# A change to a kernel

A Trainium2 kernel in Tile for eight cores. Each change is traced through the code before it is run; then its result is given, and at the end why.

## The inputs

From the reference program:

~~~python
D_MODEL = 1024
BATCH = 1
SEQ = 2048
DEPTH = 1
D_MIX = D_MODEL
HG_WIDTH = D_MIX // 2
HG_HEAD_DIM = 128
HG_HEADS = HG_WIDTH // HG_HEAD_DIM
HG_CHUNK = 64
SW_WIDTH = D_MIX - HG_WIDTH
SW_HEAD_DIM = 64
SW_Q_HEADS = SW_WIDTH // SW_HEAD_DIM
SW_KV_HEADS = SW_Q_HEADS // 4
SW_KV_WIDTH = SW_KV_HEADS * SW_HEAD_DIM
WINDOW = 128
ROPE_THETA = 500000.0
ROPE_DIM = SW_HEAD_DIM // 4
DN_ALPHA = (2.0 * DEPTH) ** 0.25
DN_BETA = (8.0 * DEPTH) ** -0.25
LN_EPS = 1e-5
RMS_EPS = 1e-6
IN_SIZES = (HG_WIDTH, HG_WIDTH, HG_WIDTH, HG_WIDTH, SW_WIDTH, SW_KV_WIDTH, SW_KV_WIDTH, SW_WIDTH)
IN_WIDTH = sum(IN_SIZES)
IN_SPLITS = tuple(int(s) for s in np.cumsum(IN_SIZES)[:-1])
kernel_name = "hybrid_hgrn2_swa_sink_deepnorm"
_first_inputs = setup_float32
_narrow_inputs = setup_float32
~~~

The reference program's inputs, by name, type and shape, before any split over the cores:

~~~text
x: bfloat16 [1, 2048, 1024]
w_in: bfloat16 [1, 1024, 3328]
lb_logits: bfloat16 [2, 512]
hg_norm_w: bfloat16 [1, 512]
sinks: bfloat16 [1, 8]
w_out: bfloat16 [1, 1024, 1024]
ln_g: bfloat16 [1, 1024]
ln_b: bfloat16 [1, 1024]
~~~

## The kernel

This version passes the check below. Parts that the changes do not touch are left out, as marked.

~~~python
import math
import ml_dtypes
import numpy as np
import concourse.bass as bass
import concourse.tile as tile
from concourse import mybir
from concourse.libnrt import get_dma_mask_from_physical, logical_to_physical_core_id
ACT = mybir.ActivationFunctionType
ALU = mybir.AluOpType
AX = mybir.AxisListType
ENG = mybir.EngineType
F32 = mybir.dt.float32
BF16 = mybir.dt.bfloat16
GROUP = [list(range(8))]
SEQ = 2048
TOK = 256
ALPHA = 2.0 ** 0.25
LN_EPS = 1e-5
RMS_EPS = 1e-6
NEG = -1.0e30
C_HQ, C_HF, C_HI, C_HG, C_AQ, C_AK, C_AG = 0, 512, 1024, 1536, 2048, 2560, 2816
SCHEDULE = (
    "hf; kv 1; tanh 1; tanh 0; kv 0; ln 1; q 1; kvc 0; scan 1; kvc 1; ln 0; q 0; rkv 1; qc 1; "
    "mid 1; halo; lc1; rq 1; eq 1; hi 1; ek 1; scan 0; qc 0; rq 0; qT_t 1; vt 1 a; ends; hq "
    "0; mid 0; esm; qT_c 1 a; kt 1; ek 0; rkv 0; eq 0; kt 0; kT_t 1; hq 1; sq 0; kT_c 1 v; "
    "ka; halo_in; decay; sc 1 1; sq 1; qt 0; qT_t 0; max 1 3; kT_t 0; sc 1 0; kT_c 0 a; hi 0; "
    "qT_c 0 v; exp 1 3; qt 1; max 1 2; qm; at 0; ktok_t; at_c 0; at 1; vt 0 v; ktok_c a; ag "
    "0; at_m 0; max 1 0; at_c 1; exp 1 2; at_m 1; max 1 1; st; exp 1 0; sc 0 1; pack; p_t 1 "
    "1; exp 1 1; den 1; ag 1; max 0 1; x1; p_c 1 1 a; max 0 3; des 1; exp 0 1; run; ms; hg 1; "
    "sag 1; sag 0; sc 0 0; ms_c v; x2; shg 1; p_t 1 0; max 0 2; exp 0 3; hg 0; p_c 1 0 v; rl "
    "1; max 0 0; gr 1; exp 0 2; pv 1; gw 1; ho 1; oa 1; exp 0 0; den 0; p_t 0 1; rms 1; p_t 0 "
    "0; p_c 0 1 v; ho 0; p_c 0 0 v; mix_t 1 1; res 1; des 0; shg 0; og 1; pv 0; mix_c 1 1 v; "
    "mix_t 1 0; rl 0; op 1 1 0; mix_c 1 0 v; rms 0; gr 0; gw 0; op 1 0 0; oa 0; op 1 1 1; bn "
    "1 0; op 1 0 1; og 0; mix_t 0 1; bn 1 1; res 0; mix_c 0 1 a; mix_t 0 0; aggr 1; op 0 1 1; "
    "rs 1; tt 1; mix_c 0 0 a; nb 1; yt 1; zn 1 a; op 0 1 0; zg 1; op 0 0 0; y 1; op 0 0 1; bn "
    "0 0; bn 0 1; aggr 0; rs 0; tt 0; nb 0; yt 0; zn 0 v; zg 0; y 0 "
)
def input_shard_spec():
    return {"x": (None, ("core_a", "core_b", "hbm"), None)}
def _tables(nc):
    ident = np.eye(128, dtype=ml_dtypes.bfloat16)
    pos = np.arange(SEQ, dtype=np.float32)
    inv = (500000.0 ** (-np.arange(0, 16, 2, dtype=np.float32) / 16)).astype(np.float32)
    ang = pos[:, None] * inv[None, :]
    c, s = np.cos(ang), np.sin(ang)
    rope = np.concatenate([c, c, -s, s], axis=1).astype(np.float32)
    t = np.arange(128)[:, None]
    j = np.arange(256)[None, :]
    band = (j > t) & (j <= t + 128)
# ... lines 50 to 53 left out
        nc.inline_tensor(ident, name="t_ident"),
# ... lines 55 to 57 left out
def kernel(tc: tile.TileContext, ins: dict, outs: list) -> None:
# ... lines 59 to 64 left out
    ) as wp, tc.psum_pool(name="psum", bufs=1) as pp:
        def bank():
            return pp.tile([128, 512], F32, name="bank", tag="bank", bufs=6)
        def trp():
            return pp.tile([128, 8, 128], BF16, name="tr", tag="tr", bufs=2)
        def wt(name, shape, dt, tag=None, bufs=1):
            return wp.tile(shape, dt, name=name, tag=tag or name, bufs=bufs)
        ident = cp.tile([128, 128], BF16, name="ident")
        nc.scalar.dma_start(out=ident[:], in_=t_ident[:, :])
        xt = cp.tile([128, 2, 1024], BF16, name="xt")
        for b in range(2):
            nc.sync.dma_start(out=xt[:, b, :], in_=x[b * 128 : b * 128 + 128, :])
        lbr = cp.tile([8, 128], BF16, name="lbr")
# ... lines 78 to 80 left out
        def bcast_load(eng, name, ap, n, late=None):
            t = cp.tile([128, n], BF16, name=name)
            d = eng.dma_start(out=t[:], in_=ap.broadcast_to([128, n]))
            if late is not None:
                late.append(d)
            return t
        def load_w(name, col, width, splits=1, late=None, columns=False):
            t = (
                cp.tile([128, 8, width], BF16, name=name, tag="w8", bufs=6)
                if width == 512
                else cp.tile([128, 8, width], BF16, name=name)
# ... lines 92 to 108 left out
        nw = bcast_load(nc.sync, "nw", ins["hg_norm_w"][0:1, :], 512, late=loads)
        w_hg = load_w("w_hg", C_HG, 512, 2, late=loads)
        w_ag = load_w("w_ag", C_AG, 512, 2, late=loads)
        wo = cp.tile([128, 8, 1024], BF16, name="wo")
        wo_loads = [
            nc.sync.dma_start(
                out=wo[:, i * 4 : i * 4 + 4, :],
                in_=w_out[i * 512 : i * 512 + 512, :].rearrange("(k p) n -> p k n", p=128),
            )
            for i in (1, 0)
        ]
        last_loads = wo_loads[1:]
        lng = bcast_load(nc.sync, "lng", ins["ln_g"][0:1, :], 1024, late=last_loads)
        lnb = bcast_load(nc.sync, "lnb", ins["ln_b"][0:1, :], 1024, late=last_loads)
        def loads_after(which, ins_, why):
            for w in which:
                tc.add_manual_dep(
                    w.ins,
                    ins_.ins.name,
                    mybir.DependencyInfo(
                        mybir.DependencyClass.Sync, mybir.DependencyReason.DATA
                    ),
                    reason=why,
                )
        zeros = cp.tile([128, 1], F32, name="zeros")
        reps = cp.tile([128, 1], F32, name="reps")
        leps = cp.tile([128, 1], F32, name="leps")
        G = wt("G", [128, 2, 513], F32)
        pid_g = nc.gpsimd.partition_id()
        pid_v = nc.vector.partition_id()
        rope = cp.tile([128, 2, 32], F32, name="rope")
        nc.gpsimd.dma_start(
            out=rope[:],
            in_=t_rope[bass.ds(pid_g * TOK, TOK), :].rearrange("(b p) c -> p b c", p=128),
        )
        mask = cp.tile([128, 2, 256], F32, name="mask")
        mask_load = nc.gpsimd.dma_start(
            out=mask[:].rearrange("p b c -> p (b c)"),
            in_=t_masks[bass.ds(pid_g, 1), :, :].rearrange("o p c -> (o p) c"),
        )
        nc.gpsimd.memset(zeros[:], 0.0)
        nc.gpsimd.memset(reps[:], RMS_EPS)
        nc.gpsimd.memset(leps[:], LN_EPS / ALPHA**2)
        lalpha = cp.tile([128, 1], F32, name="lalpha")
        nc.gpsimd.memset(lalpha[:], -math.log(ALPHA))
        nc.gpsimd.memset(G[:, :, 0:1], 0.0)
        causal = cp.tile([128, 128], BF16, name="causal")
        nc.gpsimd.memset(causal[:], 1.0)
        nc.gpsimd.affine_select(
            out=causal[:], in_=causal[:], pattern=[[1, 128]], compare_op=ALU.is_ge,
            fill=0.0, base=0, channel_multiplier=-1,
        )
        at = wt("at", [128, 8, 128], BF16)
        nc.gpsimd.memset(at[:], 0.0)
        send1 = wt("send1", [128, 8, 66], BF16)
        recv1 = wt("recv1", [128, 8, 66], BF16)
        send2 = wt("send2", [128, 8, 64], BF16)
        sin = wt("sin", [128, 8, 64], BF16)
        dcy = wt("dcy", [128, 8], F32)
        nc.gpsimd.memset(send2[:, 0, :], 0.0)
        nsink = cp.tile([128, 8], F32, name="nsink")
        with tc.manual_schedule(engines={ENG.PE, ENG.Activation, ENG.DVE}):
            warm = wt("warm", [128, 512], BF16)
            nc.vector.memset(warm[:], 0.0)
            pw = bank()
            for _ in range(6):
                nc.tensor.matmul(pw[:], warm[:, 0:128], warm[:], start=True, stop=True)
            xT = cp.tile([128, 8, 256], BF16, name="xT")
            def transpose_x(b, copy, copy2):
                ps = trp()
                for k in range(8):
                    nc.tensor.transpose(ps[:, k, :], xt[:, b, k * 128 : k * 128 + 128], ident[:])
                copy(xT[:, 0:4, b * 128 : b * 128 + 128], ps[:, 0:4, :])
                copy2(xT[:, 4:8, b * 128 : b * 128 + 128], ps[:, 4:8, :])
            def proj_feat(w, half):
                ps = bank()
                for i in range(2):
                    c = (half * 2 + i) * 128
                    for k in range(8):
                        nc.tensor.matmul(
                            ps[:, i * 256 : i * 256 + 256],
                            w[:, k, c : c + 128],
                            xT[:, k, :],
                            start=k == 0,
                            stop=k == 7,
                        )
                return ps
            def proj_tok(w, b, width=512):
                ps = bank()
                for k in range(8):
                    nc.tensor.matmul(
                        ps[:, 0:width],
                        xT[:, k, b * 128 : b * 128 + 128],
                        w[:, k, :],
                        start=k == 0,
                        stop=k == 7,
                    )
                return ps
            nc.scalar.preload_act_table_set("silu_and_others")
            transpose_x(0, nc.vector.tensor_copy, nc.scalar.copy)
            transpose_x(1, nc.vector.tensor_copy, nc.scalar.copy)
            lbp = pp.tile([128, 8], BF16, name="lbp", tag="tr", bufs=2)
            nc.tensor.transpose(lbp[:], lbr[:], ident[0:8, 0:8])
            lbs = wt("lbs", [128, 8], F32)
            nc.vector.tensor_copy(lbs[:], lbp[:])
            lbd = wt("lbd", [128, 4], F32)
            nc.vector.tensor_tensor(lbd[:], lbs[:, 0:4], lbs[:, 4:8], ALU.subtract)
            lbt = wt("lbt", [128, 4], F32)
            nc.scalar.activation(lbt[:], lbd[:], ACT.Tanh, scale=0.5)
            c0 = wt("c0", [128, 4], F32)
            c1 = wt("c1", [128, 4], F32)
            lc1 = wt("lc1", [128, 4], F32)
            nc.vector.tensor_scalar(c0[:], lbt[:], 0.25, 0.75, ALU.mult, ALU.add)
            nc.vector.tensor_scalar(c1[:], lbt[:], -0.25, 0.25, ALU.mult, ALU.add)
# ... lines 223 to 258 left out
            T = {}
            ops = {}
            ENGINE_COPY = {"v": nc.vector.tensor_copy, "a": nc.scalar.copy}
            SILU, LNEXP = "silu_and_others", "natural_log_exp_and_others"
            table = [SILU]
            def op(f):
                ops[f.__name__.rstrip("_")] = f
                return f
            def act(out_, in_, func, **kw):
                want = {ACT.Silu: SILU, ACT.Ln: LNEXP, ACT.Exp: LNEXP}.get(func)
                if want and table[0] != want:
                    nc.scalar.preload_act_table_set(want)
                    table[0] = want
                return nc.scalar.activation(out_, in_, func, **kw)
            def half(a):
                return slice(a * 2, a * 2 + 2)
            def flat(ap):
                return ap.rearrange("p h t -> p (h t)")
            @op
            def hf():
                ps = [bank(), bank()]
                for k in range(8):
# ... lines 281 to 289 left out
            @op
            def tanh(a):
                t = act(flat(thf[:, half(a), :]), T["hf"][a][:], ACT.Tanh, scale=0.5)
                if "mask" not in T:
                    T["mask"] = True
                    loads_after([mask_load], t, "the projections' weights go first")
            @op
            def lc1_():
                act(lc1[:], c1[:], ACT.Ln)
            @op
            def ln(a):
                for h in (a * 2, a * 2 + 1):
                    act(
                        lf[:, h, :], thf[:, h, :], ACT.Ln,
                        scale=c1[:, h : h + 1], bias=c0[:, h : h + 1],
                    )
            @op
            def scan(a):
                nc.vector.tensor_tensor_scan(
                    G[:, a, 1:513],
                    flat(lf[:, half(a), :]),
                    zeros[:].broadcast_to([128, 512]),
                    0.0,
                    ALU.add,
                    ALU.add,
                )
            @op
            def mid(a):
                Gb = G[:, a, 1:513].rearrange("p (u t) -> p u t", t=128)
                nc.vector.tensor_tensor(
                    lf[:, half(a), :].rearrange("p h (b t) -> p (h b) t", b=2),
                    Gb,
                    Gb[:, :, 63:64].broadcast_to([128, 4, 128]),
                    ALU.subtract,
                )
            @op
            def ends():
                Gu = G[:, :, 1:513].rearrange("p a (u t) -> p a u t", t=128)
                Gs = G[:, :, 0:512].rearrange("p a (u t) -> p a u t", t=128)
                sma = sm[:].rearrange("p i (a u) -> p i a u", a=2)
                nc.vector.tensor_tensor(sma[:, 0], Gu[:, :, :, 63], Gs[:, :, :, 0], ALU.subtract)
                nc.vector.tensor_tensor(
                    sma[:, 1], Gu[:, :, :, 127], Gu[:, :, :, 63], ALU.subtract
                )
            @op
            def ek_(a):
                for h in (a * 2, a * 2 + 1):
                    act(ek[:, h, :], lf[:, h, :], ACT.Exp, scale=-1.0, bias=lc1[:, h : h + 1])
            @op
            def esm_():
                act(esm[:], sm[:], ACT.Exp)
            @op
            def kt_(a):
                nc.vector.scalar_tensor_tensor(
                    kt[:, half(a), :], thf[:, half(a), :], 1.0, ek[:, half(a), :],
                    ALU.subtract, ALU.mult, reverse0=True,
                )
            @op
            def ka_():
                nc.vector.tensor_tensor(me[:], esv[:, 0, :, 1], esv[:, 1, :, 0], ALU.mult)
                for h in range(4):
                    nc.vector.tensor_scalar(
                        ka[:, h, :], kt[:, h, 0:128], me[:, h : h + 1], None, ALU.mult
                    )
            @op
            def decay():
                nc.vector.tensor_tensor(mem[:, 1, :], me[:], esv[:, 0, :, 0], ALU.mult)
                dt_ = wt("dt_", [128, 4], F32)
                nc.vector.tensor_tensor(dt_[:], mem[:, 1, :], esv[:, 1, :, 1], ALU.mult)
                db = dt_[:].unsqueeze(2).broadcast_to([128, 4, 2])
                nc.vector.tensor_copy(s1v[:, :, :, 64], db)
                nc.vector.tensor_tensor(s1v[:, :, :, 65], db, s1v[:, :, :, 64], ALU.subtract)
            @op
            def eq_(a):
                act(eq[:, half(a), :], lf[:, half(a), :], ACT.Exp)
            @op
            def hq(a):
                T["hq", a] = proj_feat(w_hq, a)
            @op
            def sq(a):
                act(flat(sq_[:, half(a), :]), T["hq", a][:], ACT.Silu)
            @op
            def qt_(a):
                nc.vector.tensor_tensor(
                    qt[:, half(a), :], sq_[:, half(a), :], eq[:, half(a), :], ALU.mult
                )
            @op
            def qm_():
                for h in range(4):
                    for b in range(2):
                        m = mem[:, 1, h : h + 1] if b else esv[:, 0, h, 0:1]
                        nc.vector.tensor_scalar(
                            qm[:, h, b, :], qt[:, h, b * 128 : b * 128 + 128], m, None, ALU.mult
                        )
            @op
            def ktok_t():
                ps = T["ktok"] = trp()
                for h in range(4):
                    nc.tensor.transpose(ps[:, h, :], ka[:, h, :], ident[:])
                    nc.tensor.transpose(ps[:, 4 + h, :], kt[:, h, 128:256], ident[:])
            @op
            def ktok_c(e):
                ENGINE_COPY[e](ktok[:], T["ktok"][:])
            @op
            def hi(b):
                T["hi", b] = proj_tok(w_hi, b)
            @op
            def vt_(b, e):
                ENGINE_COPY[e](vt[:, b, :], T["hi", b][:])
            @op
            def st():
                ps = T["st"] = bank()
                for h in range(4):
                    hs = slice(h * 128, h * 128 + 128)
                    nc.tensor.matmul(ps[:, hs], ktok[:, h, :], vt[:, 0, hs], start=True, stop=False)
                    nc.tensor.matmul(
                        ps[:, hs], ktok[:, 4 + h, :], vt[:, 1, hs], start=False, stop=True
                    )
            @op
            def pack():
                last = nc.vector.tensor_tensor(
                    s1v[:, :, :, 0:64],
                    T["st"][:].rearrange("p (h c v) -> p h c v", h=4, c=2),
                    esv[:, 1, :, 1:2].unsqueeze(3).broadcast_to([128, 4, 2, 64]),
                    ALU.mult,
                )
                loads_after(wo_loads[:1], last, "the state exchange goes first")
            def exchange(dst, src, stream, **how):
                with tc.collective(
                    replica_groups=GROUP, shared_outs=[dst[:]], sems=1, stream=stream
                ) as cc:
                    inc = cc.remote_dma_broadcast_einops(
                        dst[:], src[:], remote_sem=cc.sems[0], **how
                    )
                    cc.wait_inc(cc.sems[0], inc, acquire=[dst[:]])
            @op
            def halo():
                exchange(kve, kvl, "halo", repeat="R p f -> S p R f")
            @op
            def x1():
                exchange(recv1, send1, "state", rearrange="R p S f -> S p R f")
            @op
            def x2():
                exchange(sin, send2, "state", rearrange="R p S f -> S p R f")
            @op
            def run():
                nc.vector.tensor_tensor(dcy[:], recv1[:, :, 64], recv1[:, :, 65], ALU.add)
                run = wt("run", [128, 7, 64], F32)
# ... lines 438 to 446 left out
            def ms_():
                ps = T["ms"] = bank()
                for h in range(4):
                    hs = slice(h * 128, h * 128 + 128)
                    nc.tensor.matmul(ps[:, hs], ktok[:, h, :], vt[:, 0, hs], start=True, stop=True)
            @op
            def ms_c(e):
                ENGINE_COPY[e](ms[:], T["ms"][:])
            @op
# ... lines 456 to 466 left out
            @op
            def at_c(b):
                pav = T["at", b][:].rearrange("p (h t) -> p h t", h=4)
                for c in range(2):
                    nc.scalar.copy(
                        at[c * 64 : c * 64 + 64, b * 4 : b * 4 + 4, c * 64 : 128],
                        pav[c * 64 : c * 64 + 64, :, c * 64 : 128],
                    )
            @op
            def at_m(b):
                ab = at[:, b * 4 : b * 4 + 4, :]
                nc.vector.tensor_tensor(
                    ab, ab, causal[:].unsqueeze(1).broadcast_to([128, 4, 128]), ALU.mult
                )
            def rope_apply(src, b, nh, scale):
                cs = rope[:, b, 0:16].unsqueeze(1).broadcast_to([128, nh, 16])
                s0 = rope[:, b, 16:24].unsqueeze(1).broadcast_to([128, nh, 8])
# ... lines 484 to 496 left out
            @op
            def kv(b):
                T["kv", b] = proj_tok(w_kv, b, 256)
            @op
            def kvc(b):
                ps = T["kv", b]
                nc.scalar.copy(vals[b + 1], ps[:, 128:256])
                kview = ps[:, 0:128].rearrange("p (h d) -> p h d", d=64)
                dst = keys[b + 1].rearrange("p (h d) -> p h d", d=64)
                nc.scalar.copy(dst[:, :, 16:64], kview[:, :, 16:64])
            @op
            def rkv(b):
                kview = T["kv", b][:, 0:128].rearrange("p (h d) -> p h d", d=64)
                dst = keys[b + 1].rearrange("p (h d) -> p h d", d=64)
                ra, rb = rope_apply(kview, b, 2, 1.0)
                last = nc.vector.tensor_tensor(dst[:, :, 0:16], ra[:], rb[:], ALU.add)
                if b == 1:
                    loads_after(loads, last, "the halo exchange goes first")
            @op
            def q(b):
                T["q", b] = proj_tok(w_aq, b)
            @op
            def qc(b):
                q4 = T["q", b][:].rearrange("p (k j d) -> p k j d", k=2, d=64)
                dst = qr[:, b, :].rearrange("p (j k d) -> p k j d", k=2, d=64)
                for kv in range(2):
                    nc.scalar.mul(dst[:, kv, :, 16:64], q4[:, kv, :, 16:64], 0.125)
            @op
            def rq(b):
                dst = qr[:, b, :].rearrange("p (j k d) -> p k j d", k=2, d=64)
                ra, rb = rope_apply(T["q", b][:].rearrange("p (h d) -> p h d", d=64), b, 8, 0.125)
                for kv in range(2):
                    s = slice(kv * 4, kv * 4 + 4)
                    nc.vector.tensor_tensor(
                        dst[:, kv, :, 0:16], ra[:, s, :], rb[:, s, :], ALU.add
                    )
            @op
            def qT_t(b):
                ps = T["qT", b] = trp()
                for j in range(4):
                    nc.tensor.transpose(ps[:, j, :], qr[:, b, j * 128 : j * 128 + 128], ident[:])
            @op
            def qT_c(b, e):
                ENGINE_COPY[e](qT[:, b], T["qT", b][:, 0:4, :])
            KT = {1: (1, 2), 0: (0, 1)}
            @op
            def kT_t(part):
                ps = T["kT", part] = trp()
                b0, n = KT[part]
                for b in range(b0, b0 + n):
                    nc.tensor.transpose(ps[:, b, :], keys[b], ident[:])
            @op
            def kT_c(part, e):
                b0, n = KT[part]
                ENGINE_COPY[e](
                    kT[:, b0 * 128 : (b0 + n) * 128],
                    T["kT", part][:, b0 : b0 + n, :].rearrange("p b t -> p (b t)"),
                )
            @op
            def halo_in():
                halo = kve[:, bass.ds((pid_v + 7) % 8, 1), :].rearrange("p o f -> p (o f)")
                nc.vector.tensor_copy(kr[:, 0, :], halo[:, 0:128])
                nc.vector.tensor_copy(va[:, 0, :], halo[:, 128:256])
            @op
            def sc(b, j):
                pair = (j, j + 2)
                for i in pair:
# ... lines 564 to 588 left out
            @op
            def exp(b, i):
                v = T["sc", b, i]
                for k in range(2):
                    u = 2 * i + k
                    act(
                        pr[b][:, u, :], v[:, k, :], ACT.Exp, scale=-1.0,
                        bias=negm[b][:, u : u + 1], accum_out=den[b][:, u : u + 1],
                    )
            @op
            def den_(b):
                es = T["es", b] = wt("es", [128, 8], F32, "es", 2)
                nc.vector.tensor_tensor(es[:], negm[b][:], nsink[:], ALU.subtract)
            @op
            def des(b):
                act(T["es", b][:], T["es", b][:], ACT.Exp)
            @op
            def rl_(b):
                es = T["es", b]
                nc.vector.tensor_tensor(es[:], es[:], den[b][:], ALU.add)
                nc.vector.reciprocal(rl[b][:], es[:])
            @op
            def gr_(b):
                nc.gpsimd.tensor_tensor(
                    gr[:, b, :].rearrange("p (h d) -> p h d", d=64),
                    ga[:, b, :].rearrange("p (h d) -> p h d", d=64),
                    rl[b][:].unsqueeze(2).broadcast_to([128, 8, 64]),
                    ALU.mult,
                )
            @op
            def p_t(b, h):
                ps = T["pt", b, h] = trp()
                for i in range(4):
# ... lines 622 to 627 left out
            @op
            def p_c(b, h, e):
                ENGINE_COPY[e](
                    pT[b][:, h * 4 : h * 4 + 4].rearrange("p u k t -> p (u k t)"),
                    T["pt", b, h][:].rearrange("p u t -> p (u t)"),
                )
            @op
            def pv(b):
                po = T["pv", b] = bank()
                for u in range(8):
# ... lines 638 to 645 left out
            @op
            def oa(b):
                o = T["mix", b, 1] = wt("oa", [128, 512], BF16, "oa", 2)
                nc.vector.scalar_tensor_tensor(
                    o[:], T["pv", b][:], 1.0 / ALPHA, gr[:, b, :], ALU.mult, ALU.mult
                )
            @op
            def hg(b):
                T["hg", b] = proj_tok(w_hg, b)
            @op
            def shg(b):
                act(gh[:, b, :], T["hg", b][:], ACT.Silu)
            @op
            def ag(b):
                T["ag", b] = proj_tok(w_ag, b)
            @op
            def sag(b):
                act(ga[:, b, :], T["ag", b][:], ACT.Silu)
            @op
            def gw(b):
                nc.vector.tensor_tensor(gh[:, b, :], gh[:, b, :], nw[:], ALU.mult)
            @op
            def ho(b):
                po = T["ho", b] = bank()
                for h in range(4):
# ... lines 671 to 678 left out
                    nc.tensor.matmul(
                        po[:, hs], qm[:, h, b, :],
                        sin[:, h * 2 : h * 2 + 2, :].rearrange("p c v -> p (c v)"),
                        start=False, stop=True,
                    )
            @op
            def rms(b):
                ss = T["ss", b] = wt("ss", [128, 4], F32, "ss", 2)
                sq = wt("sq", [128, 512], BF16, "sq", 1)
                for h in range(4):
                    hs = slice(h * 128, h * 128 + 128)
                    act(sq[:, hs], T["ho", b][:, hs], ACT.Square, accum_out=ss[:, h : h + 1])
                act(ss[:], ss[:], ACT.Ln, scale=1.0 / 128, bias=reps[:])
                act(ss[:], ss[:], ACT.Exp, scale=-0.5, bias=lalpha[:])
            @op
            def og(b):
                o = T["mix", b, 0] = wt("og", [128, 512], BF16, "og", 2)
                for h in range(4):
                    hs = slice(h * 128, h * 128 + 128)
                    nc.vector.scalar_tensor_tensor(
                        o[:, hs], T["ho", b][:, hs], T["ss", b][:, h : h + 1], gh[:, b, hs],
                        ALU.mult, ALU.mult,
                    )
            @op
            def mix_t(b, part):
                o = T["mix", b, part]
                ps = T["mixp", b, part] = trp()
                for c in range(4):
                    nc.tensor.transpose(ps[:, c, :], o[:, c * 128 : c * 128 + 128], ident[:])
            @op
            def mix_c(b, part, e):
                ENGINE_COPY[e](
                    mixT[:, part * 4 : part * 4 + 4, b * 128 : b * 128 + 128],
                    T["mixp", b, part][:, 0:4, :],
                )
            @op
            def res(b):
                pz = T["z", b] = [bank(), bank()]
                for k in range(8):
                    nc.tensor.matmul(
                        pz[k // 4][:, (k % 4) * 128 : (k % 4) * 128 + 128],
                        xT[:, k, b * 128 : b * 128 + 128],
                        ident[:],
                        start=k % 4 == 0,
                        stop=False,
                    )
            @op
            def op_(b, part, n):
                last = ("seen", b, n) in T
                T["seen", b, n] = True
                for i in range(4):
                    nc.tensor.matmul(
                        T["z", b][n][:],
                        mixT[:, part * 4 + i, b * 128 : b * 128 + 128],
                        wo[:, part * 4 + i, n * 512 : n * 512 + 512],
                        start=False,
                        stop=last and i == 3,
                    )
            @op
            def bn(b, n):
                if ("bs", b) not in T:
                    T["bs", b] = wt("bs", [128, 2, 6], F32, "bs", 2)
                nc.vector.bn_stats(T["bs", b][:, n, :], T["z", b][n][:])
            @op
            def aggr(b):
                mv = T["mv", b] = wt("mv", [128, 2], F32, "mv", 2)
                nc.vector.bn_aggr(mv[:], T["bs", b][:].rearrange("p n s -> p (n s)"))
            @op
            def rs(b):
                r = T["rs", b] = wt("rs", [128, 2], F32, "rs", 2)
                act(r[:, 0:1], T["mv", b][:, 1:2], ACT.Ln, bias=leps[:])
                act(r[:, 0:1], r[:, 0:1], ACT.Exp, scale=-0.5)
            @op
            def nb(b):
                r = T["rs", b]
                nc.vector.scalar_tensor_tensor(
                    r[:, 1:2], T["mv", b][:, 0:1], -1.0, r[:, 0:1], ALU.mult, ALU.mult
                )
            ys = {}
            def y_of(b):
                if b not in ys:
                    ys[b] = wt(f"y{b}", [128, 1024], BF16)
                return ys[b]
            @op
            def tt(b):
                o = T["tt", b] = wt("tt", [128, 512], BF16, "tt", 2)
                nc.vector.scalar_tensor_tensor(
                    o[:], T["z", b][0][:], T["mv", b][:, 0:1], lng[:, 0:512],
                    ALU.subtract, ALU.mult,
                )
            @op
            def yt(b):
                nc.vector.scalar_tensor_tensor(
                    y_of(b)[:, 0:512], T["tt", b][:], T["rs", b][:, 0:1], lnb[:, 0:512],
                    ALU.mult, ALU.add,
                )
            @op
            def zn(b, e):
                r = T["rs", b]
                o = T["zn", b] = wt("zn", [128, 512], BF16, "zn", 2)
                if e == "a":
                    act(o[:], T["z", b][1][:], ACT.Identity, scale=r[:, 0:1], bias=r[:, 1:2])
                else:
                    nc.vector.tensor_scalar(
                        o[:], T["z", b][1][:], r[:, 0:1], r[:, 1:2], ALU.mult, ALU.add
                    )
            @op
            def zg(b):
                o = T["zn", b]
                nc.vector.tensor_tensor(o[:], o[:], lng[:, 512:1024], ALU.mult)
            @op
            def y(b):
                nc.vector.tensor_tensor(
                    y_of(b)[:, 512:1024], T["zn", b][:], lnb[:, 512:1024], ALU.add
                )
            nc.vector.tensor_scalar(nsink[:], sinks[:], -1.0, None, ALU.mult)
            for step in SCHEDULE.split(";"):
                name, *args = step.split()
                i0 = nc.get_next_instruction_name()
                ops[name](*(a if a in "av" else int(a) for a in args))
                print("OPMAP", step.strip(), "|", i0, nc.get_next_instruction_name())
        land = [
            [cp.tile([128, n, 1024], BF16, name=f"land{b}{n}", tag="w8", bufs=6) for n in (3, 4)]
            for b in range(2)
        ]
        lands = [t[:] for pair in land for t in pair]
        ov = out[0].rearrange("(r b p) d -> p b r d", b=2, p=128)
        halves = [(b, n) for b in (1, 0) for n in range(2)]
        with tc.collective(
            replica_groups=GROUP, shared_outs=lands, sems=8, stream="gather"
        ) as cc:
            def sem(b, n, far):
                return cc.sems[b * 4 + n * 2 + far]
            for arm in tc.SwitchCoreId(engines=[ENG.Pool, ENG.SP], n=128):
                rank = arm.logical % 8
                base = arm.logical - rank
                root = logical_to_physical_core_id(base)
                if rank == 0:
                    cc.wait_entry_barrier(synchronizes=lands)
                    for b, n in halves:
                        ns = slice(n * 512, n * 512 + 512)
                        nc.sync.dma_start(out=ov[:, b, 0, ns], in_=ys[b][:, ns])
                        for far, rs_ in ((0, range(1, 4)), (1, range(4, 8))):
                            tot = 0
                            for r in rs_:
                                src = logical_to_physical_core_id(base + r)
                                tot += bin(get_dma_mask_from_physical(src, root)).count("1")
                            cc.wait_inc(
                                sem(b, n, far), tot, acquire=[land[b][far][:, :, ns]]
                            )
                            nc.sync.dma_start(
                                out=ov[:, b, rs_[0] : rs_[-1] + 1, ns],
                                in_=land[b][far][:, :, ns],
                            )
                else:
                    far = int(rank >= 4)
                    for b, n in halves:
                        ns = slice(n * 512, n * 512 + 512)
                        cc.remote_dma(
                            land[b][far][:, rank - 4 if far else rank - 1, ns],
                            ys[b][:, ns],
                            remote_sem=sem(b, n, far),
                            pid=root % 8,
                            routing_id=arm.pa.rid,
                            dma_engine_mask=get_dma_mask_from_physical(arm.pa.phys, root),
                        )
~~~

## The check

Each version is built for the chip and then run in the instruction-level simulator with its race detector on. The run must end, and the outputs must be finite and agree with the reference within bounds. A version can fail by a data race, a semaphore race, a deadlock, NaN or inf, wrong values, a read of memory that it has not written, or a refusal by the build. The simulator fills memory that was never written with NaN and refuses most reads of bytes that still belong to an earlier tile. Tile gives a tile its slot at its first write; tiles of one tag take their slots in the order in which the code first writes them, while other ready work may be reordered; a deadlock over slots is found when the kernel is built.

## Change 1, to the kernel above

~~~diff
--- before.py
+++ after.py
@@ -20,20 +20,23 @@
 NEG = -1.0e30
 C_HQ, C_HF, C_HI, C_HG, C_AQ, C_AK, C_AG = 0, 512, 1024, 1536, 2048, 2560, 2816
 SCHEDULE = (
-    "hf; kv 1; tanh 1; tanh 0; kv 0; ln 1; q 1; kvc 0; scan 1; kvc 1; ln 0; q 0; rkv 1; qc 1; "
-    "mid 1; halo; lc1; rq 1; eq 1; hi 1; ek 1; scan 0; qc 0; rq 0; qT_t 1; vt 1 a; ends; hq "
-    "0; mid 0; esm; qT_c 1 a; kt 1; ek 0; rkv 0; eq 0; kt 0; kT_t 1; hq 1; sq 0; kT_c 1 v; "
-    "ka; halo_in; decay; sc 1 1; sq 1; qt 0; qT_t 0; max 1 3; kT_t 0; sc 1 0; kT_c 0 a; hi 0; "
-    "qT_c 0 v; exp 1 3; qt 1; max 1 2; qm; at 0; ktok_t; at_c 0; at 1; vt 0 v; ktok_c a; ag "
-    "0; at_m 0; max 1 0; at_c 1; exp 1 2; at_m 1; max 1 1; st; exp 1 0; sc 0 1; pack; p_t 1 "
-    "1; exp 1 1; den 1; ag 1; max 0 1; x1; p_c 1 1 a; max 0 3; des 1; exp 0 1; run; ms; hg 1; "
-    "sag 1; sag 0; sc 0 0; ms_c v; x2; shg 1; p_t 1 0; max 0 2; exp 0 3; hg 0; p_c 1 0 v; rl "
-    "1; max 0 0; gr 1; exp 0 2; pv 1; gw 1; ho 1; oa 1; exp 0 0; den 0; p_t 0 1; rms 1; p_t 0 "
-    "0; p_c 0 1 v; ho 0; p_c 0 0 v; mix_t 1 1; res 1; des 0; shg 0; og 1; pv 0; mix_c 1 1 v; "
-    "mix_t 1 0; rl 0; op 1 1 0; mix_c 1 0 v; rms 0; gr 0; gw 0; op 1 0 0; oa 0; op 1 1 1; bn "
-    "1 0; op 1 0 1; og 0; mix_t 0 1; bn 1 1; res 0; mix_c 0 1 a; mix_t 0 0; aggr 1; op 0 1 1; "
-    "rs 1; tt 1; mix_c 0 0 a; nb 1; yt 1; zn 1 a; op 0 1 0; zg 1; op 0 0 0; y 1; op 0 0 1; bn "
-    "0 0; bn 0 1; aggr 0; rs 0; tt 0; nb 0; yt 0; zn 0 v; zg 0; y 0 "
+    "hf; kv 0; tanh 1; tanh 0; kv 1; ln 1; q 0; kvc 1; scan 1; ln 0; q 1; rkv 1; qc 0; kvc 0; "
+    "scan 0; halo; lc1; rkv 0; hi 1; qc 1; mid 0; rq 1; ek 0; mid 1; eq 0; qT_t 1; kT_t 1; hq "
+    "0; vt 1 a; kt 0; eq 1; qT_c 1 v; ends; kT_c 1 a; rq 0; esm; ek 1; sc 1 0; sq 0; kt 1; hq "
+    "1; halo_in; ka; max 1 2; kT_t 0; qT_t 0; sq 1; hi 0; kT_c 0 v; qT_c 0 v; exp 1 2; qt 1; "
+    "max 1 0; decay; sc 0 1; ktok_t; exp 1 0; vt 0 v; sc 0 0; max 0 1; hg 0; ktok_c a; max 0 "
+    "0; exp 0 1; max 0 2; exp 0 0; st; max 0 3; ag 1; exp 0 2; pack; exp 0 3; den 0; qt 0; "
+    "x1; des 0; shg 0; qm; p_t 0 0; p_t 0 1; at 0; rl 0; ag 0; run; p_c 0 1 a; at_c 0; sag 1; "
+    "sc 1 1; sag 0; ms; hg 1; max 1 1; p_c 0 0 a; x2; gr 0; gw 0; exp 1 1; ms_c v; at_m 0; pv "
+    "0; max 1 3; ho 0; oa 0; at 1; exp 1 3; p_t 1 0; den 1; mix_t 0 1; rms 0; p_c 1 0 v; res "
+    "1 0; res 0 1; mix_c 0 1 v; res 0 0; at_c 1; p_t 1 1; rp 0; og 0; op 0 0 1; des 1; p_c 1 "
+    "1 a; at_m 1; mix_t 0 0; shg 1; rl 1; pv 1; mix_c 0 0 v; gr 1; ho 1; op 0 0 0; oa 1; rms "
+    "1; gw 1; mix_t 1 1; bn 0 0; op 0 1 1; rp 1; mix_c 1 1 a; og 1; cm 0 0; op 0 1 0; rs 0 0; "
+    "rw 0 0; mix_t 1 0; nb 0 0; op 1 0 1; bn 0 1; zn 0 0 1 a; zn 0 0 0 a; mix_c 1 0 v; cm 0 "
+    "1; zg 0 0; op 1 0 0; rs 0 1; y 0 0; rw 0 1; nb 0 1; res 1 1; zn 0 1 0 a; bn 1 0; op 1 1 "
+    "1; zn 0 1 1 a; zg 0 1; y 0 1; cm 1 0; op 1 1 0; rs 1 0; rw 1 0; nb 1 0; zn 1 0 0 a; bn 1 "
+    "1; zn 1 0 1 a; zg 1 0; cm 1 1; rs 1 1; y 1 0; rw 1 1; nb 1 1; zn 1 1 0 a; zn 1 1 1 v; zg "
+    "1 1; y 1 1 "
 )
 def input_shard_spec():
     return {"x": (None, ("core_a", "core_b", "hbm"), None)}
@@ -118,8 +121,16 @@
             for i in (1, 0)
         ]
         last_loads = wo_loads[1:]
-        lng = bcast_load(nc.sync, "lng", ins["ln_g"][0:1, :], 1024, late=last_loads)
-        lnb = bcast_load(nc.sync, "lnb", ins["ln_b"][0:1, :], 1024, late=last_loads)
+        lng = cp.tile([128, 512], BF16, name="lng")
+        lnb = cp.tile([128, 512], BF16, name="lnb")
+        for t, key in ((lng, "ln_g"), (lnb, "ln_b")):
+            for n in range(2):
+                last_loads.append(
+                    nc.sync.dma_start(
+                        out=t[n * 64 : n * 64 + 64, :],
+                        in_=ins[key][0:1, n * 512 : n * 512 + 512].broadcast_to([64, 512]),
+                    )
+                )
         def loads_after(which, ins_, why):
             for w in which:
                 tc.add_manual_dep(
@@ -131,8 +142,6 @@
                     reason=why,
                 )
         zeros = cp.tile([128, 1], F32, name="zeros")
-        reps = cp.tile([128, 1], F32, name="reps")
-        leps = cp.tile([128, 1], F32, name="leps")
         G = wt("G", [128, 2, 513], F32)
         pid_g = nc.gpsimd.partition_id()
         pid_v = nc.vector.partition_id()
@@ -147,10 +156,6 @@
             in_=t_masks[bass.ds(pid_g, 1), :, :].rearrange("o p c -> (o p) c"),
         )
         nc.gpsimd.memset(zeros[:], 0.0)
-        nc.gpsimd.memset(reps[:], RMS_EPS)
-        nc.gpsimd.memset(leps[:], LN_EPS / ALPHA**2)
-        lalpha = cp.tile([128, 1], F32, name="lalpha")
-        nc.gpsimd.memset(lalpha[:], -math.log(ALPHA))
         nc.gpsimd.memset(G[:, :, 0:1], 0.0)
         causal = cp.tile([128, 128], BF16, name="causal")
         nc.gpsimd.memset(causal[:], 1.0)
@@ -167,6 +172,14 @@
         dcy = wt("dcy", [128, 8], F32)
         nc.gpsimd.memset(send2[:, 0, :], 0.0)
         nsink = cp.tile([128, 8], F32, name="nsink")
+        pmean = cp.tile([128, 128], F32, name="pmean")
+        pdist = cp.tile([128, 128], F32, name="pdist")
+        for n in range(2):
+            nc.gpsimd.tensor_tensor(
+                pmean[:, n * 64 : n * 64 + 64], ident[:, 0:64], ident[:, 64:128], ALU.add
+            )
+        nc.gpsimd.tensor_scalar(pmean[:], pmean[:], 0.5, None, ALU.mult)
+        nc.gpsimd.tensor_tensor(pdist[:], ident[:], pmean[:], ALU.subtract)
         with tc.manual_schedule(engines={ENG.PE, ENG.Activation, ENG.DVE}):
             warm = wt("warm", [128, 512], BF16)
             nc.vector.memset(warm[:], 0.0)
@@ -174,12 +187,15 @@
             for _ in range(6):
                 nc.tensor.matmul(pw[:], warm[:, 0:128], warm[:], start=True, stop=True)
             xT = cp.tile([128, 8, 256], BF16, name="xT")
-            def transpose_x(b, copy, copy2):
-                ps = trp()
-                for k in range(8):
-                    nc.tensor.transpose(ps[:, k, :], xt[:, b, k * 128 : k * 128 + 128], ident[:])
-                copy(xT[:, 0:4, b * 128 : b * 128 + 128], ps[:, 0:4, :])
-                copy2(xT[:, 4:8, b * 128 : b * 128 + 128], ps[:, 4:8, :])
+            def transpose_x(b, ps, ks, copies):
+                for k in ks:
+                    nc.tensor.transpose(
+                        ps[:, k, :], xt[:, b, k * 128 : k * 128 + 128], ident[:]
+                    )
+                n = len(ks) // len(copies)
+                for i, copy in enumerate(copies):
+                    k = ks[i * n]
+                    copy(xT[:, k : k + n, b * 128 : b * 128 + 128], ps[:, k : k + n, :])
             def proj_feat(w, half):
                 ps = bank()
                 for i in range(2):
@@ -205,8 +221,11 @@
                     )
                 return ps
             nc.scalar.preload_act_table_set("silu_and_others")
-            transpose_x(0, nc.vector.tensor_copy, nc.scalar.copy)
-            transpose_x(1, nc.vector.tensor_copy, nc.scalar.copy)
+            both = (nc.vector.tensor_copy, nc.scalar.copy)
+            transpose_x(0, trp(), range(8), both)
+            transpose_x(1, trp(), range(4), both)
+            lastx = pp.tile([128, 8, 128], BF16, name="lastx", tag="bank", bufs=6)
+            transpose_x(1, lastx, range(4, 8), both)
             lbp = pp.tile([128, 8], BF16, name="lbp", tag="tr", bufs=2)
             nc.tensor.transpose(lbp[:], lbr[:], ident[0:8, 0:8])
             lbs = wt("lbs", [128, 8], F32)
@@ -687,9 +706,16 @@
                 sq = wt("sq", [128, 512], BF16, "sq", 1)
                 for h in range(4):
                     hs = slice(h * 128, h * 128 + 128)
-                    act(sq[:, hs], T["ho", b][:, hs], ACT.Square, accum_out=ss[:, h : h + 1])
-                act(ss[:], ss[:], ACT.Ln, scale=1.0 / 128, bias=reps[:])
-                act(ss[:], ss[:], ACT.Exp, scale=-0.5, bias=lalpha[:])
+                    act(
+                        sq[:, hs], T["ho", b][:, hs], ACT.Square,
+                        scale=ALPHA / math.sqrt(128.0), accum_out=ss[:, h : h + 1],
+                    )
+            @op
+            def rp(b):
+                ss = T["ss", b]
+                nc.gpsimd.tensor_scalar(
+                    ss[:], ss[:], RMS_EPS * ALPHA**2, -0.5, ALU.add, ALU.pow
+                )
             @op
             def og(b):
                 o = T["mix", b, 0] = wt("og", [128, 512], BF16, "og", 2)
@@ -712,132 +738,128 @@
                     T["mixp", b, part][:, 0:4, :],
                 )
             @op
-            def res(b):
-                pz = T["z", b] = [bank(), bank()]
-                for k in range(8):
+            def res(b, s):
+                pz = T["z", b, s] = bank()
+                for n in range(2):
                     nc.tensor.matmul(
-                        pz[k // 4][:, (k % 4) * 128 : (k % 4) * 128 + 128],
-                        xT[:, k, b * 128 : b * 128 + 128],
-                        ident[:],
-                        start=k % 4 == 0,
+                        pz[n * 64 : n * 64 + 64, :],
+                        ident[:, s * 64 : s * 64 + 64],
+                        xt[:, b, n * 512 : n * 512 + 512],
+                        start=True,
                         stop=False,
                     )
             @op
-            def op_(b, part, n):
-                last = ("seen", b, n) in T
-                T["seen", b, n] = True
-                for i in range(4):
-                    nc.tensor.matmul(
-                        T["z", b][n][:],
-                        mixT[:, part * 4 + i, b * 128 : b * 128 + 128],
-                        wo[:, part * 4 + i, n * 512 : n * 512 + 512],
-                        start=False,
-                        stop=last and i == 3,
-                    )
-            @op
-            def bn(b, n):
-                if ("bs", b) not in T:
-                    T["bs", b] = wt("bs", [128, 2, 6], F32, "bs", 2)
-                nc.vector.bn_stats(T["bs", b][:, n, :], T["z", b][n][:])
-            @op
-            def aggr(b):
-                mv = T["mv", b] = wt("mv", [128, 2], F32, "mv", 2)
-                nc.vector.bn_aggr(mv[:], T["bs", b][:].rearrange("p n s -> p (n s)"))
-            @op
-            def rs(b):
-                r = T["rs", b] = wt("rs", [128, 2], F32, "rs", 2)
-                act(r[:, 0:1], T["mv", b][:, 1:2], ACT.Ln, bias=leps[:])
-                act(r[:, 0:1], r[:, 0:1], ACT.Exp, scale=-0.5)
-            @op
-            def nb(b):
-                r = T["rs", b]
+            def op_(b, s, part):
+                last = ("seen", b, s) in T
+                T["seen", b, s] = True
+                c = b * 128 + s * 64
+                for i in range(part * 4, part * 4 + 4):
+                    for n in range(2):
+                        nc.tensor.matmul(
+                            T["z", b, s][n * 64 : n * 64 + 64, :],
+                            mixT[:, i, c : c + 64],
+                            wo[:, i, n * 512 : n * 512 + 512],
+                            start=False,
+                            stop=last and i % 4 == 3,
+                        )
+            @op
+            def bn(b, s):
+                bs = wt("bs", [128, 6], F32, "bs", 2)
+                nc.vector.bn_stats(bs[:], T["z", b, s][:])
+                mv = T["mv", b, s] = wt("mv", [128, 2], F32, "mv", 2)
+                nc.vector.bn_aggr(mv[:], bs[:])
+            @op
+            def cm(b, s):
+                mv = T["mv", b, s]
+                ps = T["cm", b, s] = pp.tile([128, 3], F32, name="cm", tag="tr", bufs=2)
+                nc.tensor.matmul(ps[:, 0:2], pmean[:], mv[:], start=True, stop=True)
+                nc.tensor.matmul(ps[:, 2:3], pdist[:], mv[:, 0:1], start=True, stop=True)
+            @op
+            def rs(b, s):
+                r = T["rs", b, s] = wt("rs", [128, 6], F32, "rs", 2)
+                nc.vector.tensor_copy(r[:, 0:3], T["cm", b, s][:])
                 nc.vector.scalar_tensor_tensor(
-                    r[:, 1:2], T["mv", b][:, 0:1], -1.0, r[:, 0:1], ALU.mult, ALU.mult
+                    r[:, 3:4], r[:, 2:3], r[:, 2:3], r[:, 1:2], ALU.mult, ALU.add
+                )
+            @op
+            def rw(b, s):
+                r = T["rs", b, s]
+                nc.gpsimd.tensor_scalar(
+                    r[:, 4:5], r[:, 3:4], LN_EPS / ALPHA**2, -0.5, ALU.add, ALU.pow
+                )
+            @op
+            def nb(b, s):
+                r = T["rs", b, s]
+                nc.vector.scalar_tensor_tensor(
+                    r[:, 5:6], r[:, 0:1], -1.0, r[:, 4:5], ALU.mult, ALU.mult
                 )
             ys = {}
-            def y_of(b):
-                if b not in ys:
-                    ys[b] = wt(f"y{b}", [128, 1024], BF16)
-                return ys[b]
-            @op
-            def tt(b):
-                o = T["tt", b] = wt("tt", [128, 512], BF16, "tt", 2)
-                nc.vector.scalar_tensor_tensor(
-                    o[:], T["z", b][0][:], T["mv", b][:, 0:1], lng[:, 0:512],
-                    ALU.subtract, ALU.mult,
-                )
-            @op
-            def yt(b):
-                nc.vector.scalar_tensor_tensor(
-                    y_of(b)[:, 0:512], T["tt", b][:], T["rs", b][:, 0:1], lnb[:, 0:512],
-                    ALU.mult, ALU.add,
-                )
-            @op
-            def zn(b, e):
-                r = T["rs", b]
-                o = T["zn", b] = wt("zn", [128, 512], BF16, "zn", 2)
+            @op
+            def zn(b, s, c, e):
+                r = T["rs", b, s]
+                if ("zn", b, s) not in T:
+                    T["zn", b, s] = wt("zn", [128, 512], BF16, "zn", 3)
+                cs = slice(c * 256, c * 256 + 256)
+                o, z = T["zn", b, s], T["z", b, s]
                 if e == "a":
-                    act(o[:], T["z", b][1][:], ACT.Identity, scale=r[:, 0:1], bias=r[:, 1:2])
+                    act(o[:, cs], z[:, cs], ACT.Identity, scale=r[:, 4:5], bias=r[:, 5:6])
                 else:
                     nc.vector.tensor_scalar(
-                        o[:], T["z", b][1][:], r[:, 0:1], r[:, 1:2], ALU.mult, ALU.add
-                    )
-            @op
-            def zg(b):
-                o = T["zn", b]
-                nc.vector.tensor_tensor(o[:], o[:], lng[:, 512:1024], ALU.mult)
-            @op
-            def y(b):
-                nc.vector.tensor_tensor(
-                    y_of(b)[:, 512:1024], T["zn", b][:], lnb[:, 512:1024], ALU.add
-                )
+                        o[:, cs], z[:, cs], r[:, 0:1], r[:, 4:5], ALU.subtract, ALU.mult
+                    )
+            @op
+            def zg(b, s):
+                o = T["zn", b, s]
+                nc.vector.tensor_tensor(o[:], o[:], lng[:], ALU.mult)
+            @op
+            def y(b, s):
+                ys[b, s] = wt(f"y{b}{s}", [128, 512], BF16)
+                nc.vector.tensor_tensor(ys[b, s][:], T["zn", b, s][:], lnb[:], ALU.add)
             nc.vector.tensor_scalar(nsink[:], sinks[:], -1.0, None, ALU.mult)
             for step in SCHEDULE.split(";"):
                 name, *args = step.split()
                 i0 = nc.get_next_instruction_name()
                 ops[name](*(a if a in "av" else int(a) for a in args))
                 print("OPMAP", step.strip(), "|", i0, nc.get_next_instruction_name())
-        land = [
-            [cp.tile([128, n, 1024], BF16, name=f"land{b}{n}", tag="w8", bufs=6) for n in (3, 4)]
-            for b in range(2)
-        ]
-        lands = [t[:] for pair in land for t in pair]
-        ov = out[0].rearrange("(r b p) d -> p b r d", b=2, p=128)
-        halves = [(b, n) for b in (1, 0) for n in range(2)]
+        pieces = [(0, 0), (0, 1), (1, 0), (1, 1)]
+        land = {
+            p: cp.tile([128, 7, 512], BF16, name=f"land{p[0]}{p[1]}", tag="w8", bufs=6)
+            for p in pieces
+        }
+        lands = [t[:] for t in land.values()]
+        ov = out[0].rearrange("(r b s t) (n c) -> b s n t r c", b=2, s=2, t=64, n=2)
+        def store(p, slots, src):
+            for n in range(2):
+                nc.sync.dma_start(
+                    out=ov[p[0], p[1], n, :, slots, :], in_=src[n * 64 : n * 64 + 64]
+                )
         with tc.collective(
             replica_groups=GROUP, shared_outs=lands, sems=8, stream="gather"
         ) as cc:
-            def sem(b, n, far):
-                return cc.sems[b * 4 + n * 2 + far]
+            def sem(i, far):
+                return cc.sems[i * 2 + far]
             for arm in tc.SwitchCoreId(engines=[ENG.Pool, ENG.SP], n=128):
                 rank = arm.logical % 8
                 base = arm.logical - rank
                 root = logical_to_physical_core_id(base)
                 if rank == 0:
                     cc.wait_entry_barrier(synchronizes=lands)
-                    for b, n in halves:
-                        ns = slice(n * 512, n * 512 + 512)
-                        nc.sync.dma_start(out=ov[:, b, 0, ns], in_=ys[b][:, ns])
+                    for i, p in enumerate(pieces):
+                        store(p, slice(0, 1), ys[p][:].unsqueeze(1))
                         for far, rs_ in ((0, range(1, 4)), (1, range(4, 8))):
                             tot = 0
                             for r in rs_:
                                 src = logical_to_physical_core_id(base + r)
                                 tot += bin(get_dma_mask_from_physical(src, root)).count("1")
-                            cc.wait_inc(
-                                sem(b, n, far), tot, acquire=[land[b][far][:, :, ns]]
-                            )
-                            nc.sync.dma_start(
-                                out=ov[:, b, rs_[0] : rs_[-1] + 1, ns],
-                                in_=land[b][far][:, :, ns],
-                            )
+                            got = land[p][:, rs_[0] - 1 : rs_[-1], :]
+                            cc.wait_inc(sem(i, far), tot, acquire=[got])
+                            store(p, slice(rs_[0], rs_[-1] + 1), got)
                 else:
-                    far = int(rank >= 4)
-                    for b, n in halves:
-                        ns = slice(n * 512, n * 512 + 512)
+                    for i, p in enumerate(pieces):
                         cc.remote_dma(
-                            land[b][far][:, rank - 4 if far else rank - 1, ns],
-                            ys[b][:, ns],
-                            remote_sem=sem(b, n, far),
+                            land[p][:, rank - 1, :],
+                            ys[p][:],
+                            remote_sem=sem(i, int(rank >= 4)),
                             pid=root % 8,
                             routing_id=arm.pa.rid,
                             dma_engine_mask=get_dma_mask_from_physical(arm.pa.phys, root),
~~~

### Trace

1. The diff in order.
 - `SCHEDULE`: new order, new steps `cm`, `rp`, `rw`, `res b s`, `op b s part`; `aggr`, `tt`, `yt` go. Touches tags `bank` (6) and `tr` (2).
 - `lng`, `lnb`: [128, 512], half n on partitions 64n to 64n+63, four loads in `last_loads`.
 - `reps`, `leps`, `lalpha` and their memsets go.
 - `pmean`, `pdist`: new F32 [128, 128], built on GpSimd from `ident`.
 - `transpose_x`: x1 is split over a `tr` tile and `lastx`, tag `bank`.
 - `rms`/`rp`: Ln and Exp become a GpSimd add and pow.
 - `res`, `op_`, `bn`, `cm`, `rs`, `rw`, `nb`, `zn`, `zg`, `y`: 64-token pieces, the two column halves stacked on partitions.
 - Gather: four `land` tiles [128, 7, 512], tag `w8`; semaphores `i * 2 + far`; output through `store`.

2. `transpose_x`. First call: n = 4, copies k = 0 to 3 and 4 to 7. Second: ks 0 to 3, n = 2, copies 0 to 1 and 2 to 3. Third: ks 4 to 7, copies 4 to 5 and 6 to 7. All of `xT` is written. `lastx` holds 8·128·2 = 2048 bytes, one bank, as a `bank` tile does.

3. Can the new order exhaust the six banks? By the uses seen, `hf` makes two; `sc b j` is taken as two (i = j, j+2), and `at` as one; their allocating lines are left out.
 - `hf`, `kv 0`: 3; both tanh release two. `kv 1`, `q 0`, `q 1`: 4. `rkv 1` and `rkv 0` release the kv banks.
 - Middle: at `sc 0 1` sc10, hi0, sc01, sc03 are live; `exp 1 0` and `vt 0` precede `sc 0 0` (4). `hg 0`: 5. After `exp 0 1` and `exp 0 0`, `st` and `ag 1` give sc03, sc02, hg0, st, ag1: 5.
 - Late: at `res 0 0` hg1, ho0, at1, z10, z01, z00 are live: exactly 6. The next bank is `pv 1`; `at_c 1`, `og 0` and `shg 1` precede it, leaving 3, so 4. `ho 1`: 5. `oa 1` and `og 1` release two before `res 1 1`.
 Every release is traced earlier than the allocation that needs it, so no cycle forms.

4. Tag `tr`, two slots. Pairs: qT1/kT1, kT0/qT0, ktok alone, p00/p01, then p10/mix01, copied by `p_c 1 0` and `mix_c 0 1` before `p_t 1 1`. Then p11, mix00, mix11, and `cm 0 0` after `mix_c 1 1`; `rs 0 0` reads it before `mix_t 1 0`; `mix_c 1 0` precedes `cm 0 1`. The last two `cm` follow reads of the earlier ones. At most two live.

5. Is a producer moved behind its reader?
 - `scan`, `mid`, `ek`, `kt` keep their order for both halves; `ends` follows both scans. `ka` follows `kt 0`, `kt 1`, `esm`; `decay` follows `ka`; `qm` follows `decay`, `qt 1`, `qt 0`.
 - `halo` follows `kvc 1`, `rkv 1`; `kT_t 1` follows `rkv 0`, `kvc 0`; `kT_t 0` follows `halo_in`. `sc 1 0` follows `qT_c 1`, `kT_c 1`; `sc 0 1` follows `kT_c 0`, `qT_c 0`.
 - `st` follows `vt 0`, `vt 1`, `ktok_c`. All four `exp` of a block precede its `p_t`; all `max` precede `den`. `gr 0` follows `rl 0`, `sag 0`. `ho 0` follows `x2`, `ms_c`, `at_m 0`, `qm`.
 - `op 0 0 1` follows `mix_c 0 1`; `op 0 0 0` follows `mix_c 0 0`; `op 1 0 1` follows `mix_c 1 1`; `op 1 0 0` follows `mix_c 1 0`. `rp 0` lies between `rms 0` and `og 0`.
 Bodies of `at_`, `max_`, `p_t`, `run` are partly left out.

6. `res`/`op_`: does the second `start=True` spoil the first half? n = 0 writes partitions 0 to 63, n = 1 writes 64 to 127 of one bank. The Trainium skill (PSUM) limits a starting matmul's clear to the bank times the 32-partition quadrants written, and finds groups in different quadrants of one bank independent. Quadrants 0 and 1 against 2 and 3: closed. K is 128 in both, so these are column tiles of one row tile, which may share a bank. Value: `ident[:, s*64 : +64]` transposed times `xt` gives tokens s·64 on, columns n·512 on. `xt` has its own single slot and is never rewritten. `op 0 0 1` runs i = 4 to 7, stop false; `op 0 0 0` runs i = 0 to 3, stop at i = 3 for both n. Eight contraction blocks each.

7. `cm`. `pmean[p, j]` is 0.5 where p and j agree modulo 64, so columns 0 and 1 are the two halves' average mean and variance. `pdist` gives half the means' difference d. `rs` forms d·d + variance, the exact total for equal counts of 512. The second starting matmul clears bits in the bank, not data, and column group 0:2 has already finished. Operands are F32 on both sides. `pmean` and `pdist` are written by GpSimd after `ident`'s load; tile dependencies order these.

8. `rp`, `rw`. `ss` = α²/128·Σx²; adding ε·α² and raising to -0.5 gives (mean + ε)^-0.5/α, what exp(-0.5·ln - ln α) gave. `rw` uses ε/α² as `leps` did. Both operands lie in SBUF, so GpSimd's lack of a PSUM port does not matter. Is `ALU.pow` accepted there? The Trainium skill does not say; no printed line refuses it. The removed constants have no printed reader left.

9. `zn`. "a": z·r4 + r5 with r5 = -mean·r4; "v": (z - r0)·r4. Equal. `zn 1 1 0 a` and `zn 1 1 1 v` read one bank from ScalarE and VectorE: a collision? Tile orders same-bank accesses of two engines within a tensor. Slots: `rs 1 0` follows both `zn 0 0`; `rs 1 1` follows both `zn 0 1`; `bn 1 0` follows `cm 0 0`; the fourth `zn` tile, with 3 slots, follows `y 0 0`. `lng` on partition 64n + t holds columns n·512, matching z.

10. Gather. Rank r writes `land[p][:, r-1, :]`, [128, 512]. Root: far 0 has ranks 1 to 3, `got` = 0:3, output slots 1:4; far 1 has 4 to 7, `got` = 3:7, slots 4:8. Semaphores: i = 0 uses 0, 1; i = 3 uses 6, 7; eight declared. Each total sums mask bits of exactly the ranks signalling that semaphore, one DMA per piece. A `land` takes 7168 bytes in an 8192-byte slot. `ov` maps token r·256 + b·128 + s·64 + t, r = 8; shapes [64, k, 512] match and writes are disjoint. `wait_entry_barrier(synchronizes=lands)` stays.

11. Space: `lng`/`lnb` save 2048 bytes per partition, `tt` 2048; `zn` adds 1024, `pmean`/`pdist` 1024. No growth.

12. No fault found. The riskiest new access is the pair of accumulations open in one z bank, closed by `pz[n * 64 : n * 64 + 64, :]` falling in separate quadrants. The bank peak of 6 is closed by `at_c 1`, `og 0` and `shg 1` before `pv 1`. The remaining doubt is the builder's acceptance of GpSimd pow and the left-out bodies. The forecast is a pass.

Verdict before the run: it passes the check (chance of passing: 82 in 100).

### Result

The version was refused by the build.

~~~text
AssertionError: tensor_scalar on nc.gpsimd: op0=add and op1=pow must each be one of bypass, add, subtract, mult, max, min, is_equal, is_gt, is_ge, is_le, is_lt, the Pool engine's TENSOR_SCALAR op set (neuron-cc: NCC_IXCG966 "Instruction engine check failed (Pool)"; a bit-vector op pair is a Vector-engine-only form there, NCC_IBIR766). not_equal and the bit-vector ops run on nc.vector.tensor_scalar; divide, pow, mod and abs_max on neither engine's tensor_scalar
~~~

## Trying a fix

The message refuses a `tensor_scalar` on `nc.gpsimd` whose pair is op0=add, op1=pow: `pow` is outside the Pool engine's set, and `nc.vector.tensor_scalar` takes it no more. Step 8 of the trace raised this question and left it open. The change wrote that pair twice: in `rp`, on `ss[:]` with `RMS_EPS * ALPHA**2`, and in `rw`, from `r[:, 3:4]` to `r[:, 4:5]` with `LN_EPS / ALPHA**2`. The build stops at one of them; curing only that one would leave the other. A repair has to supply (v + eps)^-0.5 by another route. Moving to VectorE cannot. The add is allowed on Pool and stays; ScalarE then takes `ACT.Ln` and `ACT.Exp` with scale -0.5, since exp(-0.5 ln v) is v^-0.5. With epsilon already added and alpha folded into the squares, no bias constant has to return.

~~~diff
--- before.py
+++ after.py
@@ -715,6 +715,8 @@
                 ss = T["ss", b]
                 nc.gpsimd.tensor_scalar(
-                    ss[:], ss[:], RMS_EPS * ALPHA**2, -0.5, ALU.add, ALU.pow
-                )
+                    ss[:], ss[:], RMS_EPS * ALPHA**2, None, ALU.add
+                )
+                act(ss[:], ss[:], ACT.Ln)
+                act(ss[:], ss[:], ACT.Exp, scale=-0.5)
             @op
             def og(b):
@@ -786,6 +788,8 @@
                 r = T["rs", b, s]
                 nc.gpsimd.tensor_scalar(
-                    r[:, 4:5], r[:, 3:4], LN_EPS / ALPHA**2, -0.5, ALU.add, ALU.pow
-                )
+                    r[:, 4:5], r[:, 3:4], LN_EPS / ALPHA**2, None, ALU.add
+                )
+                act(r[:, 4:5], r[:, 4:5], ACT.Ln)
+                act(r[:, 4:5], r[:, 4:5], ACT.Exp, scale=-0.5)
             @op
             def nb(b, s):
~~~

Both pow pairs are gone, and the single-operation form on Pool already occurs in `pmean`. `act` loads the table set that Ln and Exp share whenever a Silu came before. The steps stay between `rms` and `og`, and between `rs` and `nb`, so every dependency points backwards in the schedule. No tile, bank or semaphore is added. What remains is a second fault that the refusal hid, in the stacked halves, the F32 matmuls of `cm` or the gather; the trace found none there. Chance of passing: 82 in 100.

The patched version passed the check.

The pass confirms that `pow` was the fault the build stopped at and that `ACT.Ln` followed by `ACT.Exp` gives the power within the bounds; the patched version was not run on a chip. It cures both bodies, though no run tested either hunk alone. Given up is the power on GpSimd: it returns to ScalarE, and `rp 1`, after `shg 1`, has to load the Ln and Exp table again.

## Why change 1 failed

The deciding rule comes from the message: each op of a Pool `tensor_scalar` must lie in a fixed set, and the message makes no exception for operands, shapes or memory spaces. Before the change these powers were formed by Ln and Exp on ScalarE, with `reps`, `leps` and `lalpha` as bias tiles, so no `tensor_scalar` had to take one. The step loop traces `rp 0` before `rw 0 0`, so `rp 0` is the first of the two to reach the build.

On a chip. The build refuses this version, so no program exists and nothing reaches a chip.

The trace in hindsight. Step 8 is the step that failed. It asked "Is `ALU.pow` accepted there?" and then took the absence of a printed refusal as acceptance. The lines themselves were printed in full, so the left-out bodies had no part in this.

What the code showed was that the Ln and Exp pair on ScalarE made this power before, and that the unchanged printed Pool compute calls give no precedent for `pow`: memsets, `affine_select` and a `tensor_tensor` with `ALU.mult`. No printed line therefore showed the pair accepted on that engine. The op set comes from the message, which ties it to an engine check of neuron-cc.

Step 12 named this doubt but ranked it beneath the two accumulations in one z bank, and its "No fault found" and its forecast of a pass were false. The algebra of step 8 is right. The patched version differs from the failing one only in `rp` and `rw`, so the check found no second fault in the rest of the change.

To carry over. When a change writes a `tensor_scalar` on Pool, check each of op0 and op1 against the set that the message lists. `pow` is outside it, and VectorE's `tensor_scalar` does not take it either; here the add could stay on Pool, with Ln and Exp on ScalarE making the power.
